# A change to a kernel

A Trainium2 kernel in Tile for eight cores. Each change is traced through the code before it is run; then its result is given, and at the end why.

## The inputs

From the reference program:

~~~python
D_MODEL = 1024
BATCH = 1
SEQ = 512
DEPTH = 1
PLE_DIM = 256
D_MIX = D_MODEL
HEAD_DIM = 64
RMS_EPS = 1e-6
CONV_W = D_MIX // 4
CONV_K = 3
NSA_HEADS = 6
NSA_KV_HEADS = 2
NSA_GROUP = NSA_HEADS // NSA_KV_HEADS
NSA_W = NSA_HEADS * HEAD_DIM
NSA_KV_W = NSA_KV_HEADS * HEAD_DIM
CMP_BLOCK = 32
CMP_STRIDE = 16
SLC_BLOCK = 64
SLC_TOPK = 16
WIN = 512
Q_BLOCK = 128
FORCE_SCORE = 1e4
DIL_PAIRS = ((128, 1), (512, 4), (2048, 16))
DIL_HEADS_PER_PAIR = 2
DIL_HEADS = DIL_HEADS_PER_PAIR * len(DIL_PAIRS)
DIL_W = DIL_HEADS * HEAD_DIM
DIL_BLOCK = 128
IN_SIZES = ((CONV_W,) * 4
            + (NSA_W,) + (NSA_KV_W,) * 6
            + (NSA_HEADS * 3, NSA_W)
            + (DIL_W,) * 4)
D_IN = sum(IN_SIZES)
kernel_name = "hymba_conv_nsa_dilated_hybrid"
_drawn_inputs = setup_float32
def setup_float32(seed: int = 0) -> dict:
    key = jax.random.key(0)
    ks = jax.random.split(key, 13)
    f32 = jnp.float32
    x = jax.random.normal(ks[0], (BATCH, SEQ, D_MODEL), f32)
    p = jax.random.normal(ks[1], (DEPTH, BATCH, SEQ, PLE_DIM), f32)
    norm_mix = 1.0 + 0.05 * jax.random.normal(ks[2], (DEPTH, D_MODEL), f32)
    w_in = jax.random.normal(ks[3], (DEPTH, D_MODEL, D_IN), f32) * D_MODEL ** -0.5
    conv_w = jax.random.normal(ks[4], (DEPTH, CONV_K, CONV_W), f32) * CONV_K ** -0.5
    conv_b = 0.02 * jax.random.normal(ks[5], (DEPTH, CONV_W), f32)
    cmp_pe = 0.5 * jax.random.normal(ks[6], (DEPTH, 2, CMP_BLOCK, HEAD_DIM), f32)
    cmp_w1 = jax.random.normal(ks[7], (DEPTH, 2, CMP_BLOCK * HEAD_DIM, HEAD_DIM), f32) * (CMP_BLOCK * HEAD_DIM) ** -0.5
    cmp_w2 = jax.random.normal(ks[8], (DEPTH, 2, HEAD_DIM, HEAD_DIM), f32) * HEAD_DIM ** -0.5
    w_out = jax.random.normal(ks[9], (DEPTH, D_MIX, D_MODEL), f32) * D_MIX ** -0.5
    w_ple_gate = jax.random.normal(ks[10], (DEPTH, D_MODEL, D_MODEL), f32) * D_MODEL ** -0.5
    w_ple_proj = jax.random.normal(ks[11], (DEPTH, PLE_DIM, D_MODEL), f32) * PLE_DIM ** -0.5
    norm_final = 1.0 + 0.05 * jax.random.normal(ks[12], (D_MODEL,), f32)
    return {"x": x, "p": p, "norm_mix": norm_mix, "w_in": w_in, "conv_w": conv_w,
            "conv_b": conv_b, "cmp_pe": cmp_pe, "cmp_w1": cmp_w1, "cmp_w2": cmp_w2,
            "w_out": w_out, "w_ple_gate": w_ple_gate, "w_ple_proj": w_ple_proj,
            "norm_final": norm_final}
def setup_float32(seed=0):
    import zlib
    import numpy as np
    out = dict(_drawn_inputs(seed))
    spreads = {}
    factors = {'conv_b': 8.0}
    for name, (base, spread) in spreads.items():
        noise = np.random.default_rng([zlib.crc32(name.encode()), seed]).standard_normal(out[name].shape)
        drawn = base * np.exp(spread * noise) if base else spread * noise
        out[name] = __import__('jax').numpy.asarray(drawn.astype(out[name].dtype))
    for name, factor in factors.items():
        out[name] = (out[name] * factor).astype(out[name].dtype)
    return out
def setup_inputs():
    return {k: jnp.asarray(v).astype(jnp.bfloat16) for k, v in setup_float32(0).items()}
~~~

## The kernel

This version passes the check below. Parts that the changes do not touch are left out, as marked.

~~~python
import ml_dtypes
import numpy as np
from concourse import mybir, bass
from concourse.libnrt import ArmIdentity
from concourse.kernels.custom_comms.operand import get_peer_info
BF = mybir.dt.bfloat16
F32 = mybir.dt.float32
I32 = mybir.dt.int32
AF = mybir.ActivationFunctionType
OP = mybir.AluOpType
AX = mybir.AxisListType
ET = mybir.EngineType
NEG = -1.0e30
ENGS = {ET.PE, ET.Activation, ET.DVE, ET.Pool}
EPS = 1e-6
GRP = [list(range(8))]
C_AB, C_AC, C_AH, C_AZ = 0, 256, 512, 768
C_NQ, C_KC, C_VC = 1024, 1408, 1536
C_KV = 1664
C_G, C_NZ = 2176, 2194
C_DQ, C_DK, C_DV, C_DZ = 2578, 2962, 3346, 3730
# ... lines 22 to 25 left out
def bc_mid(ap, n):
    return ap.unsqueeze(1).to_broadcast([ap.shape[0], n] + list(ap.shape[1:]))
def bc_last(ap, n):
    return ap.unsqueeze(len(ap.shape)).to_broadcast(list(ap.shape) + [n])
def silu_rows(c, pool, ps, rs, out, rows=slice(0, 128), nm="z"):
    nc = c.nc
    zh = pool.tile([128, 512], F32, name="zh", tag="zh", bufs=2)
    th = pool.tile([128, 512], F32, name="th", tag="th", bufs=2)
    nc.vector.scalar_tensor_tensor(zh[rows], ps, 0.5, rs, op0=OP.mult, op1=OP.mult)
    nc.scalar.activation(th[rows], zh[rows], AF.Tanh)
    if len(out.shape) == 3:
        v = lambda t: t[rows].rearrange("p (s t) -> p s t", s=8)
        nc.vector.scalar_tensor_tensor(out, v(th), 1.0, v(zh), op0=OP.add, op1=OP.mult)
    else:
        nc.vector.scalar_tensor_tensor(out, th[rows], 1.0, zh[rows], op0=OP.add, op1=OP.mult)
def proj_fm(c, psum, w, c0, m):
    nc = c.nc
    ps = psum.tile([128, 512], F32, name="pp", tag="pp", bufs=4)
    for k in range(8):
        nc.tensor.matmul(ps[0:m], lhsT=w[:, k, c0:c0 + m], rhs=c.xgv[:, k, :], start=(k == 0), stop=(k == 7))
    return ps
# ... lines 47 to 51 left out
def prep(c, psum, pool, krows, w):
    nc = c.nc
    if krows is not None:
        c.ksc = pool.tile([128, 1], F32, name="ksc")
        nc.vector.memset(c.ksc[:], 1.0)
        nc.vector.memset(c.ksc[krows], 0.125)
    gp = psum.tile([128, 16], BF, name="gp", tag="T", bufs=2)
    nc.tensor.transpose(gp[:], c.gr[:], c.ident[0:16, 0:16])
    nc.vector.tensor_copy(c.g16[:], gp[:, 0:8])
    ss = psum.tile([128, 512], F32, name="ss", tag="pp", bufs=4)
    pp = psum.tile([128, 512], F32, name="pp", tag="pp", bufs=4)
    def xg(t0, t1):
        sl = slice(8 * t0, 8 * t1)
        nc.vector.tensor_tensor(c.xg[:, sl].rearrange("p (t k) -> p t k", k=8), c.xT[:, sl].rearrange("p (t k) -> p t k", k=8),
                                bc_mid(c.g16[:], t1 - t0), op=OP.mult)
    def sumsq(t0, t1):
        for k in range(8):
            nc.tensor.matmul(ss[:, t0:t1], lhsT=c.ones[:], rhs=c.sqv[:, k, t0:t1], start=(k == 0), stop=(k == 7))
    def proj(t0, t1):
        for k in range(8):
            nc.tensor.matmul(pp[:, t0:t1], lhsT=w[:, k, :], rhs=c.xgv[:, k, t0:t1], start=(k == 0), stop=(k == 7))
    for q in range(3):
        nc.scalar.activation(c.sq[:, 1024 * q:1024 * q + 1024], c.xT[:, 1024 * q:1024 * q + 1024], AF.Square)
    for q in range(3):
        xg(128 * q, 128 * q + 128)
    nc.vector.tensor_tensor(c.sq[:, 3072:4096], c.xT[:, 3072:4096], c.xT[:, 3072:4096], op=OP.mult)
    xg(384, 512)
    nc.vector.tensor_copy(c.gf32[:], gp[:, 8:16])
    warm(c, psum, 10)
    sumsq(0, 256)
    sumsq(256, 512)
    proj(0, 512)
    c.rs = pool.tile([128, 512], F32, name="rs")
    ln = pool.tile([128, 512], F32, name="ln")
    nc.scalar.activation(ln[:], ss[:], AF.Ln, scale=1.0 / 1024.0, bias=c.eps[:])
    nc.scalar.activation(c.rs[:], ln[:], AF.Exp, scale=-0.5)
    nc.scalar.preload_act_table_set("exp_and_others")
    return pp
def prep_pool(c, pool):
    nc = c.nc
    rsb = pool.tile([1, 512], BF, name="rsb")
    nc.gpsimd.tensor_copy(rsb[:], c.rs[0:1])
    c.rsb = rsb
    for n in range(8):
        nc.gpsimd.tensor_scalar(c.gfd[:, n], c.ident[:], c.gf32[:, n:n + 1], None, op0=OP.mult)
    nc.gpsimd.memset(c.F_in[:], 0.0)
    nc.gpsimd.tensor_copy(c.xown[:], c.xTv[:, :, 64 * c.S:64 * c.S + 64])
def send(c, i):
    src, dst = ((c.K_out, c.K_in), (c.Z_out, c.Z_in), (c.E_out, c.E_in))[i]
    pat = {"rearrange": "R p S f -> S p R f"} if i else {"repeat": "R p f -> S p R f"}
    c.inc = getattr(c, "inc", {})
    c.inc[i] = c.cc.remote_dma_broadcast_einops(dst[:], src[:], remote_sem=c.cc.sems[i], **pat)
def recv(c, i):
    c.cc.wait_inc(c.cc.sems[i], c.inc[i], acquire=[(c.K_in, c.Z_in, c.E_in)[i][:]])
def rstd_tok(c, psum, pool, perms):
    nc = c.nc
    n = len(perms)
    pt = psum.tile([128, 16], F32, name="rt", tag="T", bufs=2)
    for i, sl in enumerate(perms):
        nc.tensor.matmul(pt[:, i:i + 1], lhsT=c.rsb[0:1, sl], rhs=c.ones[0:1, 0:1], start=True, stop=True)
# ... lines 112 to 132 stand in the diff
    for k in range(2):
        nc.tensor.transpose(ptp[:, 64 * k:64 * k + 64], c.pr[:, 128 * k:128 * k + 128], c.ident[0:64, 0:64])
    nc.scalar.copy(c.pT[:], ptp[:].rearrange("p (k t) -> p k t", k=2))
    ppp = psum.tile([128, 8, 64], F32, name="ppp", tag="pp", bufs=4)
    for n in range(8):
        for k in range(2):
            nc.tensor.matmul(ppp[:, n], lhsT=c.wp[:, k, 128 * n:128 * n + 128], rhs=c.pT[:, k], start=(k == 0), stop=(k == 1))
    nc.scalar.activation(c.pph[:], ppp[:], AF.Copy, scale=0.5)
def role_A(c, S):
    g, b = S // 2, S % 2
    nc, tc, ins = c.nc, c.tc, c.ins
    win = ins["w_in"][0].rearrange("(k p) n -> p k n", p=128)
    with tc.sbuf_pool(name="a%d" % S, bufs=1) as pool, tc.psum_pool(name="aps%d" % S, bufs=1) as psum:
        w2 = pool.tile([128, 8, 128], BF, name="wA2")
        w3 = pool.tile([128, 8, 128], BF, name="wA3")
# ... lines 148 to 160 stand in the diff
            nc.gpsimd.memset(cmask[:], NEG)
# ... lines 162 to 176 stand in the diff
            nc.vector.tensor_copy(k1[64:128], kq[0:64])
            nc.vector.tensor_copy(k0[0:64], kq[0:64])
            p3 = proj_fm(c, psum, w3, 0, 128)
            q01 = pool.tile([128, 512], BF, name="q01")
            nc.vector.tensor_tensor(q01[:], p3[:], rs[:], op=OP.mult)
# ... lines 182 to 188 left out
            def stage_S(i):
                n = 128 * (i + 1)
                P = {}
                for h in (2, 0, 1):
                    qt, kt = hq[h]
                    sp = psum.tile([128, 512], F32, name="S", tag="pp", bufs=4)
                    nc.tensor.matmul(sp[:, 0:n], lhsT=qt[:, 128 * i:128 * i + 128], rhs=kt[:, 0:n],
                                     start=True, stop=False)
                    nc.tensor.matmul(sp[:, n - 128:n], lhsT=c.ident[:], rhs=c.tri[:], start=False, stop=True)
                    nm = pool.tile([128, 1], F32, name="nm", tag="nm", bufs=6)
                    nc.vector.tensor_reduce(nm[:], sp[:, 0:n], axis=AX.X, op=OP.max, negate=True)
                    pr = pool.tile([128, 512], BF, name="pr", tag="pr", bufs=12)
                    nc.scalar.activation(pr[:, 0:n], sp[:, 0:n], AF.Exp, bias=nm[:], accum_out=den[:, i, h:h + 1])
                    P[h] = pr
                st[i] = P
            def stage_N(i):
# ... lines 205 to 209 left out
                for h in range(3):
                    ps_ = pool.tile([128, 512], BF, name="ps", tag="ps", bufs=12)
                    nc.vector.tensor_scalar(ps_[:, 0:n], st[i][h][:, 0:n], sc[:, h:h + 1], None, op0=OP.mult)
                    Ps.append(ps_)
                st[i] = Ps
            def stage_T(i):
                n = 128 * (i + 1)
                out = []
                for h in range(3):
                    tp = psum.tile([128, 512], BF, name="T", tag="T" if h < 2 else "pp", bufs=2 if h < 2 else 4)
                    for j in range(i + 1):
                        nc.tensor.transpose(tp[:, 128 * j:128 * j + 128], st[i][h][:, 128 * j:128 * j + 128], c.ident[:])
                    pt = pool.tile([128, 512], BF, name="pt", tag="pt", bufs=12)
                    (nc.vector.tensor_copy if h == 0 else nc.scalar.copy)(pt[:, 0:n], tp[:, 0:n])
                    out.append(pt)
                st[i] = out
# ... lines 226 to 233 stand in the diff
                    if i in own:
# ... lines 235 to 241 stand in the diff
                sa = psum.tile([128, 2, 3, 32], F32, name="sa", tag="O", bufs=2)
                nc.tensor.matmul(sa[:], lhsT=c.ident[:], rhs=cmask[:].unsqueeze(2).to_broadcast([128, 2, 3, 32]), start=True, stop=False, skip_group_check=True)
                for h, (qt, kt) in enumerate(((q01, kc0), (q01, kc1), (kq, kc1))):
                    for ib in range(2):
                        i = 2 * b + ib
                        nc.tensor.matmul(sa[:, ib, h], lhsT=qt[:, 128 * i:128 * i + 128], rhs=kt, start=False,
                                         stop=True, skip_group_check=True)
# ... lines 249 to 252 left out
                nc.vector.tensor_tensor(SCf, saf, bc_last(mx[:], 32), op=OP.subtract)
                st["PC"] = PC = pool.tile([128, 6, 32], F32, name="PC")
                nc.scalar.activation(PC[:], SCf, AF.Exp)
            def cmp_N():
                PC = st["PC"]
                dn = pool.tile([128, 6], F32, name="cdn")
                nc.vector.tensor_reduce(dn[:], PC[:], axis=AX.X, op=OP.add)
# ... lines 260 to 264 left out
                nc.vector.tensor_tensor(PCb[:], PC[:], bc_last(dn[:], 32), op=OP.mult)
# ... lines 266 to 306 left out
def role_C(c, S):
    j = S - 4
    nc, tc, ins = c.nc, c.tc, c.ins
    win = ins["w_in"][0].rearrange("(k p) n -> p k n", p=128)
    def hc(base, p):
        o = base + 64 * (2 * p + j)
        return win[:, :, o:o + 64]
    with tc.sbuf_pool(name="c%d" % S, bufs=1) as pool, tc.psum_pool(name="cps%d" % S, bufs=1) as psum:
        wqk = [pool.tile([128, 8, 128], BF, name="wqk%d" % p) for p in range(3)]
        wv = pool.tile([128, 8, 192], BF, name="wv")
# ... lines 317 to 321 left out
        mdram = nc.inline_tensor(masks.astype(ml_dtypes.bfloat16), name="masks%d" % S)
# ... lines 323 to 325 left out
        wz = pool.tile([128, 8, 128], BF, name="wz")
        for p in range(3):
            eng = nc.sync if p else nc.scalar
            eng.dma_start(out=wqk[p][:, :, 0:64], in_=hc(C_DQ, p))
            eng.dma_start(out=wqk[p][:, :, 64:128], in_=hc(C_DK, p))
        nc.sync.dma_start(out=mB[:], in_=mdram[:, :])
        for p in range(3):
# ... lines 333 to 340 stand in the diff
            p0 = prep(c, psum, pool, slice(64, 128), wqk[0])
# ... lines 342 to 348 stand in the diff
            perm = lambda ap: ap.rearrange("p (c a) -> p a c", c=4)
            nat = lambda ap: ap.rearrange("p (a c) -> p a c", c=4)
            nm = pool.tile([128, 3, 4], F32, name="cnm")
            den = pool.tile([128, 3, 4], F32, name="cden")
            P0 = pool.tile([128, 4, 256], BF, name="P0")
            P12 = pool.tile([128, 2, 4, 128], BF, name="P12")
            def qk_evac(pi, ps):
                q, k = qk[pi]
                nc.vector.tensor_tensor(perm(q[0:64]), nat(ps[0:64]), nat(rs[0:64]), op=OP.mult)
                nc.vector.scalar_tensor_tensor(perm(k[0:64]), nat(ps[64:128]), 0.125, nat(rs[64:128]), op0=OP.mult, op1=OP.mult)
            def S12(pi):
                q, k = qk[pi]
                mm = c.tri[:] if pi == 1 else m4
                sp = psum.tile([128, 4, 128], F32, name="S12", tag="pp", bufs=4)
                for cc in range(4):
                    cs = slice(128 * cc, 128 * cc + 128)
                    nc.tensor.matmul(sp[:, cc], lhsT=q[:, cs], rhs=k[:, cs], start=True, stop=False)
                    nc.tensor.matmul(sp[:, cc], lhsT=c.ident[:], rhs=mm, start=False, stop=True)
                nc.vector.tensor_reduce(nm[:, pi], sp[:], axis=AX.X, op=OP.max, negate=True)
                for cc in range(4):
                    nc.scalar.activation(P12[:, pi - 1, cc], sp[:, cc], AF.Exp, bias=nm[:, pi, cc:cc + 1], accum_out=den[:, pi, cc:cc + 1])
            for ag in range(4):
                src = p0[0:64, 128 * ag:128 * ag + 128].rearrange("p (a c) -> p c a", c=4)
                r_ = rs[0:64, 128 * ag:128 * ag + 128].rearrange("p (a c) -> p c a", c=4)
                nc.vector.tensor_tensor(zq[0:64, :, ag, 32 * ag:32 * ag + 32], src, r_, op=OP.mult)
            nc.vector.scalar_tensor_tensor(k0[0:64], p0[64:128], 0.125, rs[64:128], op0=OP.mult, op1=OP.mult)
            p1 = proj_fm(c, psum, wqk[1], 0, 128)
            qk_evac(1, p1)
            for cc in range(4):
                sp = psum.tile([128, 256], F32, name="S0", tag="pp", bufs=4)
# ... lines 379 to 387 left out
            pz = proj_fm(c, psum, wz, 0, 128)
# ... lines 389 to 415 left out
            for cc in range(4):
                nc.vector.tensor_scalar(Q12[:, 0, cc], P12[:, 0, cc], e[:, 1, cc:cc + 1], None, op0=OP.mult)
                nc.scalar.activation(Q12[:, 1, cc], P12[:, 1, cc], AF.Copy, scale=e[:, 2, cc:cc + 1])
            for cc in range(4):
                nc.vector.tensor_scalar(Q0[:, cc], P0[:, cc], e[:, 0, cc:cc + 1], None, op0=OP.mult)
            V0 = pool.tile([128, 4, 64], BF, name="V0")
            nc.vector.tensor_tensor(V0[:], pva[:], bc_last(rsT[:, 0:4], 64), op=OP.mult)
            V12 = pool.tile([128, 4, 128], BF, name="V12")
            nc.vector.tensor_tensor(V12[:], pvb[:], bc_last(rsT[:, 4:8], 128), op=OP.mult)
            s2_pre(c, psum)
            PT0 = pool.tile([128, 2, 4, 128], BF, name="PT0")
            PT12 = pool.tile([128, 2, 512], BF, name="PT12")
            def tr12(pi):
                tp = psum.tile([128, 512], BF, name="T", tag="T", bufs=2)
                for cc in range(4):
                    nc.tensor.transpose(tp[:, 128 * cc:128 * cc + 128], Q12[:, pi, cc], c.ident[:])
                (nc.scalar.copy if pi else nc.vector.tensor_copy)(PT12[:, pi], tp[:])
            def tr0(s):
                tp = psum.tile([128, 512], BF, name="T0", tag="pp", bufs=4)
                for cc in range(4):
                    nc.tensor.transpose(tp[:, 128 * cc:128 * cc + 128], Q0[:, cc, 128 * s:128 * s + 128], c.ident[:])
                (nc.vector.tensor_copy if s else nc.scalar.copy)(PT0[:, s], tp[:].rearrange("p (c a) -> p c a", c=4))
            tr12(1)
# ... lines 439 to 444 stand in the diff
            for cc in range(4):
                cs = slice(128 * cc, 128 * cc + 128)
                nc.tensor.matmul(o01[64:128, cs], lhsT=V12[:, cc, 0:64], rhs=PT12[:, 0, cs], start=True, stop=True)
            for ag in range(4):
                a = slice(32 * ag, 32 * ag + 32)
                if ag > 0:
                    nc.tensor.matmul(ov[:, :, a], lhsT=V0[:, ag - 1], rhs=PT0[:, 0, :, a], start=True, stop=False)
# ... lines 452 to 572 stand in the diff
    with tc.psum_pool(name="ps2%d" % S, bufs=1) as ps2, tc.sbuf_pool(name="s2%d" % S, bufs=1) as sp, \
            tc.manual_schedule(engines={ET.PE, ET.Activation, ET.DVE}):
# ... lines 575 to 581 stand in the diff
                for n in range(4 * hf, 4 * hf + 4):
                    nc.tensor.matmul(phs[hf][:, n - 4 * hf], lhsT=c.wo[:, k, 128 * n:128 * n + 128], rhs=y, start=False,
                                     stop=(last and k == ks[-1][0]), skip_group_check=True)
        def dummy(n):
            for _ in range(n):
                nc.tensor.matmul(pt3[0][:], lhsT=c.ones[:], rhs=c.ones2[:], start=True, stop=True)
        send(c, 1)
# ... lines 589 to 609 stand in the diff
        wo_mm(1, late, True)
        h2b = sp.tile([128, 8, 64], BF, name="h2b")
        nc.scalar.copy(h2b[:, 0:4], phs[0][:])
        nc.vector.tensor_copy(h2b[:, 4:8], phs[1][:])
        h2p = sp.tile([128, 8, 64], BF, name="h2p")
        nc.vector.tensor_tensor(h2p[:, 0:4], phs[0][:], c.pph[:, 0:4], op=OP.add)
        nc.vector.tensor_tensor(h2p[:, 4:8], phs[1][:], c.pph[:, 4:8], op=OP.add)
        h3 = sp.tile([128, 8, 64], BF, name="h3")
        sq3 = sp.tile([128, 8, 64], BF, name="sq3")
        th = sp.tile([128, 8, 64], BF, name="th2")
        pgs = [ps2.tile([128, 2, 64], F32, name="pg%d" % q, tag="pg%d" % q, bufs=1) for q in range(4)]
        for kh in range(2):
            for q in range(4):
                for i in range(2):
                    n = 2 * q + i
                    for k in range(4 * kh, 4 * kh + 4):
                        nc.tensor.matmul(pgs[q][:, i], lhsT=c.wg[:, k, 128 * n:128 * n + 128], rhs=h2b[:, k],
                                         start=(k == 0 and i == 0), stop=(k == 7), skip_group_check=True)
        for q in range(4):
            nc.scalar.activation(th[:, 2 * q:2 * q + 2], pgs[q][:], AF.Tanh, scale=0.5)
        nc.scalar.preload_act_table_set("natural_log_exp_and_others")
        def g1(q):
            s = slice(2 * q, 2 * q + 2)
# ... lines 633 to 659 left out
def kernel(tc, ins, outs):
    nc = tc.nc
    c = Ctx()
    c.nc, c.tc, c.ins = nc, tc, ins
    out = outs[0]
    pid = nc.partition_id()
    with tc.sbuf_pool(name="common", bufs=1) as pool:
# ... lines 667 to 669 left out
        c.xTv, c.xgv, c.sqv = [t[:].rearrange("p (t k) -> p k t", k=8) for t in (c.xT, c.xg, c.sq)]
# ... lines 671 to 674 left out
        xv = ins["x"][0].rearrange("t (k p) -> (t k) p", p=128)
# ... lines 676 to 678 left out
        nc.gpsimd.dma_start(out=c.gr[0:8], in_=ins["norm_mix"][0].rearrange("(k p) -> k p", p=128))
        nc.gpsimd.dma_start(out=c.gr[8:16], in_=ins["norm_final"].rearrange("(k p) -> k p", p=128))
        c.pr = pool.tile([64, 256], BF, name="pr")
        c.pT = pool.tile([128, 2, 64], BF, name="pT")
        c.pph = pool.tile([128, 8, 64], BF, name="pph")
        c.wo = pool.tile([128, 8, 1024], BF, name="wo")
        c.wg = pool.tile([128, 8, 1024], BF, name="wg")
        c.wp = pool.tile([128, 2, 1024], BF, name="wp")
        c.xown = pool.tile([128, 8, 64], BF, name="xown")
# ... lines 688 to 698 stand in the diff
        c.ones = c.ones2[:, 0:128]
        c.one32 = pool.tile([1, 1], F32, name="one32")
        c.eps = pool.tile([128, 1], F32, name="eps")
        nc.vector.memset(c.ones2[:], 1.0)
        nc.vector.memset(c.one32[:], 1.0)
        nc.vector.memset(c.eps[:], EPS)
        zt = pool.tile([128, 2304], F32, name="zt")
        nc.vector.memset(zt[:], 0.0)
        c.zt = zt[:].bitcast(BF)
        nc.gpsimd.memset(c.K_out[:], 0.0)
        nc.gpsimd.memset(c.ident[:], 1.0)
        nc.gpsimd.affine_select(out=c.ident[:], in_=c.ident[:], pattern=[[-1, 128]], compare_op=OP.is_equal, fill=0.0, base=0, channel_multiplier=1)
        nc.gpsimd.memset(c.tri[:], NEG)
        nc.gpsimd.affine_select(out=c.tri[:], in_=c.tri[:], pattern=[[1, 128]], compare_op=OP.is_ge, fill=0.0, base=-1, channel_multiplier=-1)
        with tc.psum_pool(name="ps0", bufs=1) as ps0:
# ... lines 714 to 716 left out
        with tc.collective(replica_groups=GRP, shared_outs=[c.E_in[:], c.Z_in[:], c.K_in[:]], sems=3) as c.cc:
            for arm in tc.Switch(7 - pid, 8):
                S = c.S = 7 - arm
                if S < 4:
# ... lines 721 to 728 stand in the diff
        nc.scalar.dma_start(out=ov[0, :, 0], in_=F_out[0:64])
        nc.scalar.dma_start(out=ov[1, :, 0], in_=F_out[64:128])
        with tc.collective(replica_groups=GRP, shared_outs=[F_in], sems=1) as cc:
            (recv,) = cc.sems
            place = {a.logical: a.pa for a in (ArmIdentity(k, n=128) for k in range(128))}
            for arm in tc.SwitchCoreId([ET.Pool, ET.SP], n=128):
                r = arm.logical % 8
                pas = [place[arm.logical - r + q] for q in range(8)]
                if r:
                    peer = get_peer_info(arm.pa, pas[0])
                    cc.remote_dma(F_in[:, r], F_out[:], remote_sem=recv, pid=peer.peer_pid, routing_id=peer.peer_routing_id,
                                  dma_engine_mask=peer.peer_dma_mask)
                else:
                    cc.wait_entry_barrier(synchronizes=[F_in])
                    cc.wait_inc(recv, sum(get_peer_info(pas[q], pas[0]).peer_dma_mask.bit_count() for q in range(1, 8)), acquire=[F_in])
                    for h in range(2):
                        nc.sync.dma_start(out=ov[h, :, 1:8], in_=F_in[64 * h:64 * h + 64, 1:8])
~~~

## The check

Each version is built for the chip and then run in the instruction-level simulator with its race detector on. The run must end, and the outputs must be finite and agree with the reference within bounds. A version can fail by a data race, a semaphore race, a deadlock, NaN or inf, wrong values, a read of memory that it has not written, or a refusal by the build. The simulator fills memory that was never written with NaN and refuses most reads of bytes that still belong to an earlier tile. Tile gives a tile its slot at its first write; tiles of one tag take their slots in the order in which the code first writes them, while other ready work may be reordered; a deadlock over slots is found when the kernel is built.

## Change 1, to the kernel above

~~~diff
--- before.py
+++ after.py
@@ -112,21 +112,22 @@
     rsT = pool.tile([128, n], F32, name="rsT")
     nc.vector.tensor_copy(rsT[:], pt[:, 0:n])
     return rsT
-def s2_prefetch(c, eng, part):
+def s2_prefetch(c, part):
+    dma = c.nc.sync.dma_start
     wo = c.ins["w_out"][0]
     wg = c.ins["w_ple_gate"][0].rearrange("(k p) n -> p k n", p=128)
     if part == 0:
-        eng.dma_start(out=c.pr[:], in_=c.ins["p"][0, 0])
-        eng.dma_start(out=c.wp[:], in_=c.ins["w_ple_proj"][0].rearrange("(k p) n -> p k n", p=128))
-        return
-    eng.dma_start(out=c.wo[:, 6:8, :], in_=wo[0:256, :].rearrange("(j r) n -> r j n", j=2))
-    eng.dma_start(out=c.wo[0:64, 2:4, :], in_=wo[640:768, :].rearrange("(j r) n -> r j n", j=2))
-    eng.dma_start(out=c.wo[64:128, 2:4, :], in_=wo[768:896, :].rearrange("(j r) n -> r j n", j=2))
-    eng.dma_start(out=c.wo[0:64, 4:6, :], in_=wo[256:640, :].rearrange("(g r) n -> r g n", g=2)[128:192])
-    eng.dma_start(out=c.wo[64:128, 4:6, :], in_=wo[896:1024, :].rearrange("(j r) n -> r j n", j=2))
-    eng.dma_start(out=c.wo[:, 0:2, :], in_=wo[256:640, :].rearrange("(g r) n -> r g n", g=2)[0:128])
-    for q in range(4):
-        eng.dma_start(out=c.wg[:, 2 * q:2 * q + 2, :], in_=wg[:, 2 * q:2 * q + 2, :])
+        dma(out=c.pr[:], in_=c.ins["p"][0, 0])
+        dma(out=c.wp[:], in_=c.ins["w_ple_proj"][0].rearrange("(k p) n -> p k n", p=128))
+    elif part == 1:
+        dma(out=c.wo[:, 6:8, :], in_=wo[0:256, :].rearrange("(j r) n -> r j n", j=2))
+        dma(out=c.wo[0:64, 3:5, :], in_=wo[640:768, :].rearrange("(j r) n -> r j n", j=2))
+        dma(out=c.wo[64:128, 3:5, :], in_=wo[768:896, :].rearrange("(j r) n -> r j n", j=2))
+        dma(out=c.wo[:, 5, :], in_=wo[896:1024, :])
+        dma(out=c.wo[:, 0:3, :], in_=wo[256:640, :].rearrange("(j r) n -> r j n", j=3))
+    else:
+        for q in range(4):
+            dma(out=c.wg[:, 2 * q:2 * q + 2, :], in_=wg[:, 2 * q:2 * q + 2, :])
 def s2_pre(c, psum):
     nc = c.nc
     ptp = psum.tile([128, 128], BF, name="ptp", tag="T", bufs=2)
@@ -148,13 +149,18 @@
         wv = pool.tile([128, 8, 73], BF, name="wAv")
         ks = C_KV + 256 * b + 64 * g
         q0 = C_NQ + 192 * g
+        qa, qb = (q0, q0 + 128) if g == 0 else (q0 + 64, q0)
         nc.scalar.dma_start(out=w2[:, :, 0:64], in_=win[:, :, ks:ks + 64])
-        nc.scalar.dma_start(out=w2[:, :, 64:128], in_=win[:, :, q0 + 128:q0 + 192])
-        nc.scalar.dma_start(out=w3[:], in_=win[:, :, q0:q0 + 128])
+        nc.scalar.dma_start(out=w2[:, :, 64:128], in_=win[:, :, qb:qb + 64])
+        nc.scalar.dma_start(out=w3[:], in_=win[:, :, qa:qa + 128])
         nc.sync.dma_start(out=wv[:, :, 0:64], in_=win[:, :, ks + 128:ks + 192])
-        nc.sync.dma_start(out=wv[:, :, 64:73], in_=win[:, :, C_G + 9 * g:C_G + 9 * g + 9])
-        s2_prefetch(c, nc.sync, 0)
-        s2_prefetch(c, nc.sync, 1)
+        if g == 0:
+            nc.sync.dma_start(out=wv[:, :, 64:73], in_=win[:, :, C_G:C_G + 9])
+        else:
+            nc.sync.dma_start(out=wv[:, :, 64:70], in_=win[:, :, C_G + 12:C_G + 18])
+            nc.sync.dma_start(out=wv[:, :, 70:73], in_=win[:, :, C_G + 9:C_G + 12])
+        for part in range(3):
+            s2_prefetch(c, part)
         with tc.manual_schedule(engines=ENGS):
             send(c, 0)
             cmask = pool.tile([128, 2, 32], BF, name="cmask")
@@ -162,15 +168,20 @@
             for ib in range(2):
                 nc.gpsimd.affine_select(out=cmask[:, ib], in_=cmask[:, ib], pattern=[[16, 32]], compare_op=OP.is_ge,
                                         fill=0.0, base=30 - 128 * (2 * b + ib), channel_multiplier=-1)
-            K = c.K_in[:, 6 + g]
-            kc0, kc1 = K[:, 0:32], K[:, 32:64]
-            vz = K[0:96, 64:256].rearrange("p (h n) -> p h n", h=3)
+            kc0, kc1 = c.zt[:, 1344:1376], c.zt[:, 1376:1408]
+            vz = c.zt[0:96, 1152:1344].rearrange("p (h n) -> p h n", h=3)
+            R3 = slice(64 * g, 64 * g + 64)
             p2 = prep(c, psum, pool, slice(0, 64), w2)
             rs = c.rs
             prep_pool(c, pool)
             nc.gpsimd.memset(c.Z_out[:], 0.0)
-            nc.gpsimd.memset(c.E_out[64:128, :, 64:128], 0.0)
+            nc.gpsimd.memset(c.E_out[64 - 64 * g:128 - 64 * g, :, 64:128], 0.0)
             recv(c, 0)
+            nc.gpsimd.tensor_copy(kc0[0:64], c.K_in[0:64, 7, 32 * g:32 * g + 32])
+            nc.gpsimd.tensor_copy(kc1[64:128], c.K_in[64:128, 7, 32 * g:32 * g + 32])
+            for h in range(3):
+                r = slice(32 * h, 32 * h + 32)
+                nc.gpsimd.tensor_copy(vz[r, h], c.K_in[r, 7, 64 + 64 * g:128 + 64 * g])
             kq = pool.tile([128, 512], BF, name="kq")
             nc.vector.scalar_tensor_tensor(kq[:], p2[:], c.ksc[:], rs[:], op0=OP.mult, op1=OP.mult)
             k0, k1 = c.zt[:, 0:512], c.zt[:, 512:1024]
@@ -226,8 +237,7 @@
             def stage_O(i):
                 o = psum.tile([128, 256], F32, name="O", tag="O", bufs=2)
                 for h in range(3):
-                    r0 = 64 if h == 1 else 0
-                    dst = o[r0:r0 + 64, 0:128] if h < 2 else o[0:64, 128:256]
+                    dst = o[64 * h:64 * h + 64, 0:128] if h < 2 else o[R3, 128:256]
                     for j in range(i + 1):
                         nc.tensor.matmul(dst, lhsT=V[:, j], rhs=st[i][h][:, 128 * j:128 * j + 128],
                                          start=(j == 0), stop=(j == i and i not in own))
@@ -235,7 +245,7 @@
                         nc.tensor.matmul(dst, lhsT=vz[0:96, h], rhs=st["pcT"][0:96, (i - 2 * b) * 128:(i - 2 * b) * 128 + 128],
                                          start=False, stop=True)
                 (nc.scalar.copy if i in own else nc.vector.tensor_copy)(c.E_out[:, 2 * i:2 * i + 2, 0:64], o[:, 0:128].rearrange("p (s t) -> p s t", s=2))
-                nc.scalar.copy(c.E_out[0:64, 2 * i:2 * i + 2, 64:128], o[0:64, 128:256].rearrange("p (s t) -> p s t", s=2))
+                nc.scalar.copy(c.E_out[R3, 2 * i:2 * i + 2, 64:128], o[R3, 128:256].rearrange("p (s t) -> p s t", s=2))
             SC = pool.tile([128, 2, 3, 32], F32, name="SC")
             SCf = SC[:].rearrange("p i h n -> p (i h) n")
             def cmp_S():
@@ -333,8 +343,8 @@
             nc.sync.dma_start(out=wv[:, :, 64 * p:64 * p + 64], in_=hc(C_DV, p))
         for p in range(2):
             nc.sync.dma_start(out=wz[:, :, 64 * p:64 * p + 64], in_=hc(C_DZ, p))
-        s2_prefetch(c, nc.sync, 0)
-        s2_prefetch(c, nc.sync, 1)
+        for part in range(3):
+            s2_prefetch(c, part)
         with tc.manual_schedule(engines=ENGS):
             zq = c.zt[:, 0:2048].rearrange("p (c g a) -> p c g a", c=4, g=4)
             send(c, 0)
@@ -342,7 +352,7 @@
             rs = c.rs
             prep_pool(c, pool)
             nc.gpsimd.memset(c.Z_out[:], 0.0)
-            nc.gpsimd.memset(c.E_out[0:64, :, 64:128], 0.0)
+            nc.gpsimd.memset(c.E_out[64 - 64 * j:128 - 64 * j, :, 64:128], 0.0)
             recv(c, 0)
             k0 = c.zt[:, 2048:2560]
             qk = [None] + [(c.zt[:, o:o + 512], c.zt[:, o + 512:o + 1024]) for o in (2560, 3584)]
@@ -439,6 +449,7 @@
             tr12(0)
             tr0(1)
             tr0(0)
+            R3 = slice(64 * j, 64 * j + 64)
             o01 = psum.tile([128, 512], F32, name="o01", tag="O", bufs=2)
             o2 = psum.tile([128, 512], F32, name="o2", tag="O", bufs=2)
             ov = o01[0:64].rearrange("p (c a) -> p c a", c=4)
@@ -452,121 +463,156 @@
                 nc.tensor.matmul(ov[:, :, a], lhsT=V0[:, ag], rhs=PT0[:, 1, :, a], start=(ag == 0), stop=True)
             for cc in range(4):
                 cs = slice(128 * cc, 128 * cc + 128)
-                nc.tensor.matmul(o2[64:128, cs], lhsT=V12[:, cc, 64:128], rhs=PT12[:, 1, cs], start=True, stop=True)
+                nc.tensor.matmul(o2[R3, cs], lhsT=V12[:, cc, 64:128], rhs=PT12[:, 1, cs], start=True, stop=True)
             dst = lambda rr, m0: c.E_out[rr, :, m0:m0 + 64].rearrange("p s (a c) -> p c s a", c=4)
             src = lambda o_, rr: o_[rr].rearrange("p (c s a) -> p c s a", c=4, s=8)
             zv = szA[:].rearrange("p (s a c) -> p c s a", s=8, c=4)
             al = slice(0, 128)
-            nc.scalar.copy(dst(slice(64, 128), 64), src(o2, slice(64, 128)))
+            nc.scalar.copy(dst(R3, 64), src(o2, R3))
             nc.vector.tensor_tensor(dst(al, 0), src(o01, al), zv, op=OP.mult)
-def role_D(c, S):
-    j = S - 6
+def role_V(c, S):
     nc, tc, ins = c.nc, c.tc, c.ins
     win = ins["w_in"][0].rearrange("(k p) n -> p k n", p=128)
     with tc.sbuf_pool(name="d%d" % S, bufs=1) as pool, tc.psum_pool(name="dps%d" % S, bufs=1) as psum:
         W = {}
-        def load(nm_, eng, *parts):
-            W[nm_] = t = pool.tile([128, 8, 128], BF, name="w" + nm_)
-            for o, base, n in parts:
-                eng.dma_start(out=t[:, :, o:o + n], in_=win[:, :, base:base + n])
-        load("ac", nc.scalar, (0, C_AC + 128 * j, 128))
-        load("kcv", nc.scalar, (0, C_KC + 64 * j, 64), (64, C_VC + 64 * j, 64))
-        load("ah", nc.sync, (0, C_AH + 128 * j, 128))
+        for nm_, eng, base in (("ac", nc.scalar, C_AC), ("ah", nc.scalar, C_AH), ("az", nc.sync, C_AZ), ("ab", nc.sync, C_AB)):
+            W[nm_] = pool.tile([128, 8, 256], BF, name="w" + nm_)
+            eng.dma_start(out=W[nm_][:], in_=win[:, :, base:base + 256])
+        cvr = pool.tile([4, 256], BF, name="cvr")
+        nc.sync.dma_start(out=cvr[0:3], in_=ins["conv_w"][0])
+        nc.sync.dma_start(out=cvr[3:4], in_=ins["conv_b"])
+        s2_prefetch(c, 0)
+        s2_prefetch(c, 1)
+        s2_prefetch(c, 2)
+        zo = c.Z_out[:].rearrange("p s (m t) -> p s m t", m=4)
+        v3 = lambda t: t[:].rearrange("p (s t) -> p s t", s=8)
+        with tc.manual_schedule(engines=ENGS):
+            send(c, 0)
+            us = [pool.tile([128, 514], BF, name="u%d" % j) for j in range(2)]
+            for u in us:
+                nc.gpsimd.memset(u[:, 0:2], 0.0)
+            def mul(ps, nm_):
+                t = pool.tile([128, 512], BF, name=nm_, tag=nm_, bufs=2)
+                nc.vector.tensor_tensor(t[:], ps[:], c.rs[:], op=OP.mult)
+                return t
+            pac = prep(c, psum, pool, None, W["ac"][:, :, 0:128])
+            rs = c.rs
+            ac = mul(pac, "ac")
+            cv = pool.tile([128, 2, 4], F32, name="cv")
+            cvd = pool.tile([128, 2, 3, 128], BF, name="cvd")
+            szs = []
+            ys = []
+            for j in range(2):
+                pah = proj_fm(c, psum, W["ah"], 128 * j, 128)
+                if j == 0:
+                    for jj in range(2):
+                        pcv = psum.tile([128, 4], BF, name="pcv", tag="T", bufs=2)
+                        nc.tensor.transpose(pcv[:], cvr[:, 128 * jj:128 * jj + 128], c.ident[0:4, 0:4])
+                        nc.vector.tensor_copy(cv[:, jj], pcv[:])
+                        for i in range(3):
+                            nc.gpsimd.tensor_scalar(cvd[:, jj, i], c.ident[:], cv[:, jj, i:i + 1], None, op0=OP.mult)
+                    prep_pool(c, pool)
+                    nc.gpsimd.memset(c.E_out[:], 0.0)
+                    nc.gpsimd.memset(zo[:, :, 2:4], 0.0)
+                    recv(c, 0)
+                ah = mul(pah, "ah")
+                nc.vector.tensor_tensor(us[j][:, 2:514], ac[:], ah[:], op=OP.mult)
+                if j == 0:
+                    pac = proj_fm(c, psum, W["ac"], 128, 128)
+                    ac = mul(pac, "ac")
+            for j in range(2):
+                paz = proj_fm(c, psum, W["az"], 128 * j, 128)
+                sz = pool.tile([128, 512], F32, name="sz%d" % j)
+                silu_rows(c, pool, paz[:], rs[:], sz[:])
+                py = psum.tile([128, 512], F32, name="py", tag="O", bufs=2)
+                for i in range(3):
+                    nc.tensor.matmul(py[:], lhsT=cvd[:, j, i], rhs=us[j][:, i:i + 512], start=(i == 0), stop=(i == 2))
+                y = pool.tile([128, 512], BF, name="y%d" % j)
+                nc.vector.scalar_tensor_tensor(y[:], py[:], cv[:, j, 3:4], sz[:], op0=OP.add, op1=OP.mult)
+                ys.append(y)
+            for j in range(2):
+                pab = proj_fm(c, psum, W["ab"], 128 * j, 128)
+                ab = mul(pab, "ab")
+                nc.vector.tensor_tensor(zo[:, :, j], v3(ab), v3(ys[j]), op=OP.mult)
+            s2_pre(c, psum)
+def role_K(c, S):
+    nc, tc, ins = c.nc, c.tc, c.ins
+    win = ins["w_in"][0].rearrange("(k p) n -> p k n", p=128)
+    with tc.sbuf_pool(name="d%d" % S, bufs=1) as pool, tc.psum_pool(name="dps%d" % S, bufs=1) as psum:
+        wk = pool.tile([128, 8, 256], BF, name="wk")
+        wz = pool.tile([128, 8, 512], BF, name="wz")
         cw1 = pool.tile([128, 32, 64], BF, name="cw1")
         pen = pool.tile([32, 2, 64], BF, name="pen")
-        cvr = pool.tile([4, 128], BF, name="cvr")
         cw2 = pool.tile([128, 128], BF, name="cw2")
+        nc.scalar.dma_start(out=wk[:], in_=win[:, :, C_KC:C_KC + 256])
+        for kv in range(2):
+            nc.scalar.dma_start(out=cw1[64 * kv:64 * kv + 64], in_=ins["cmp_w1"][0, kv].rearrange("(l e) o -> e l o", e=64))
         nc.sync.dma_start(out=pen[:], in_=ins["cmp_pe"][0].rearrange("v l e -> l v e"))
-        for kv in range(2):
-            nc.sync.dma_start(out=cw1[64 * kv:64 * kv + 64], in_=ins["cmp_w1"][0, kv].rearrange("(l e) o -> e l o", e=64))
-        nc.sync.dma_start(out=cvr[0:3], in_=ins["conv_w"][0][:, 128 * j:128 * j + 128])
-        nc.sync.dma_start(out=cvr[3:4], in_=ins["conv_b"][:, 128 * j:128 * j + 128])
-        load("az", nc.sync, (0, C_AZ + 128 * j, 128))
+        nc.sync.dma_start(out=wz[:, :, 0:384], in_=win[:, :, C_NZ:C_NZ + 384])
         for h in range(2):
             nc.sync.dma_start(out=cw2[0:64, 64 * h:64 * h + 64], in_=ins["cmp_w2"][0, 0])
         nc.sync.dma_start(out=cw2[64:128, 0:64], in_=ins["cmp_w2"][0, 1])
-        load("z", nc.sync, (0, C_NZ + 192 * j, 128))
-        load("z2", nc.sync, (0, C_NZ + 192 * j + 128, 64), (64, C_DZ + 64 * (4 + j), 64))
-        load("ab", nc.sync, (0, C_AB + 128 * j, 128))
-        s2_prefetch(c, nc.sync, 0)
-        s2_prefetch(c, nc.sync, 1)
-        zo = c.Z_out[:].rearrange("p s (m t) -> p s m t", m=3)
+        nc.sync.dma_start(out=wz[:, :, 384:512], in_=win[:, :, C_DZ + 256:C_DZ + 384])
+        s2_prefetch(c, 0)
+        s2_prefetch(c, 1)
+        zo = c.Z_out[:].rearrange("p s (m t) -> p s m t", m=4)
         with tc.manual_schedule(engines=ENGS):
-            u = pool.tile([128, 514], BF, name="u")
-            nc.gpsimd.memset(u[:, 0:2], 0.0)
-            hk = c.zt[0:64, 1024:1056]
-            hv = c.zt[:, 1056:1152].rearrange("p (h n) -> p h n", h=3)
-            kc0, kc1 = c.K_out[:, 0:32], c.K_out[:, 32:64]
-            vz = c.K_out[0:96, 64:256].rearrange("p (h n) -> p h n", h=3)
-            pac = prep(c, psum, pool, None, W["ac"])
-            rs = c.rs
-            ac = pool.tile([128, 512], BF, name="ac")
-            nc.vector.tensor_tensor(ac[:], pac[:], rs[:], op=OP.mult)
-            p1 = proj_fm(c, psum, W["kcv"], 0, 128)
-            KC = pool.tile([128, 16, 34], BF, name="KC")
-            nc.vector.tensor_tensor(KC[:, :, 1:33], p1[:].rearrange("p (n j) -> p j n", j=16),
-                                    rs[:].rearrange("p (n j) -> p j n", j=16), op=OP.mult)
-            pe = psum.tile([128, 32], BF, name="peT", tag="T", bufs=2)
-            nc.tensor.transpose(pe[:], pen[:].rearrange("l v e -> l (v e)"), c.ident[0:32, 0:32])
-            nc.scalar.copy(KC[:, :, 0], pe[:, 0:16])
-            nc.scalar.copy(KC[:, :, 33], pe[:, 16:32])
-            pcv = psum.tile([128, 4], BF, name="pcv", tag="T", bufs=2)
-            nc.tensor.transpose(pcv[:], cvr[:], c.ident[0:4, 0:4])
-            cv = pool.tile([128, 4], F32, name="cv")
-            nc.vector.tensor_copy(cv[:], pcv[:])
-            cvd = pool.tile([128, 3, 128], BF, name="cvd")
-            for i in range(3):
-                nc.gpsimd.tensor_scalar(cvd[:, i], c.ident[:], cv[:, i:i + 1], None, op0=OP.mult)
-            pah = proj_fm(c, psum, W["ah"], 0, 128)
-            ah = pool.tile([128, 512], BF, name="ah")
-            nc.vector.tensor_tensor(ah[:], pah[:], rs[:], op=OP.mult)
+            hk = c.zt[0:64, 1024:1088].rearrange("p (g n) -> p g n", g=2)
+            hv = c.zt[:, 1088:1280].rearrange("p (g h n) -> p g h n", g=2, h=3)
+            wkv = wk[:].rearrange("p k (v g e) -> p k v g e", v=2, g=2)
+            KC = pool.tile([128, 16, 2, 34], BF, name="KC")
+            for g in range(2):
+                if g == 0:
+                    p1 = prep(c, psum, pool, None, wkv[:, :, :, 0])
+                    rs = c.rs
+                else:
+                    p1 = psum.tile([128, 512], F32, name="pp", tag="pp", bufs=4)
+                    for k in range(8):
+                        nc.tensor.matmul(p1[:], lhsT=wkv[:, k, :, g], rhs=c.xgv[:, k, :], start=(k == 0), stop=(k == 7))
+                    pe = psum.tile([128, 32], BF, name="peT", tag="T", bufs=2)
+                    nc.tensor.transpose(pe[:], pen[:].rearrange("l v e -> l (v e)"), c.ident[0:32, 0:32])
+                    nc.scalar.copy(KC[:, :, :, 0], bc_last(pe[:, 0:16], 2))
+                    nc.scalar.copy(KC[:, :, :, 33], bc_last(pe[:, 16:32], 2))
+                nc.vector.tensor_tensor(KC[:, :, g, 1:33], p1[:].rearrange("p (n j) -> p j n", j=16),
+                                        rs[:].rearrange("p (n j) -> p j n", j=16), op=OP.mult)
             pcs = []
             for kv in range(2):
                 r = slice(64 * kv, 64 * kv + 64)
-                pc = psum.tile([128, 64], F32, name="pc%d" % kv, tag="O", bufs=2)
+                pc = psum.tile([128, 2, 64], F32, name="pc%d" % kv, tag="O", bufs=2)
                 for l in range(32):
                     if l < 16:
-                        nc.tensor.matmul(pc[r, 0:32], lhsT=cw1[r, l], rhs=KC[r, l, 0:32], start=(l == 0), stop=False, skip_group_check=True)
+                        nc.tensor.matmul(pc[r, :, 0:32], lhsT=cw1[r, l], rhs=KC[r, l, :, 0:32], start=(l == 0), stop=False, skip_group_check=True)
                     else:
-                        nc.tensor.matmul(pc[r, 1:33], lhsT=cw1[r, l], rhs=KC[r, l - 16, 2:34], start=False, stop=(l == 31), skip_group_check=True)
+                        nc.tensor.matmul(pc[r, :, 1:33], lhsT=cw1[r, l], rhs=KC[r, l - 16, :, 2:34], start=False, stop=(l == 31), skip_group_check=True)
                 pcs.append(pc)
-            zc = pool.tile([128, 31], F32, name="czc")
-            tcn = pool.tile([128, 31], F32, name="ctn")
+            pz = proj_fm(c, psum, wz, 0, 128)
+            zc = pool.tile([128, 2, 31], F32, name="czc")
+            tcn = pool.tile([128, 2, 31], F32, name="ctn")
             for kv in range(2):
                 r, pc = slice(64 * kv, 64 * kv + 64), pcs[kv]
-                nc.vector.tensor_scalar(zc[r], pc[r, 1:32], pc[r, 0:1], pc[r, 32:33], op0=OP.add, op1=OP.add)
+                nc.vector.tensor_scalar(zc[r], pc[r, :, 1:32], pc[r, 0, 0:1], pc[r, 0, 32:33], op0=OP.add, op1=OP.add)
             nc.scalar.activation(tcn[:], zc[:], AF.Tanh, scale=0.5)
-            nc.vector.scalar_tensor_tensor(hk[:, 0:31], tcn[0:64], 1.0, zc[0:64], op0=OP.add, op1=OP.mult)
-            nc.vector.scalar_tensor_tensor(hv[64:128, :, 0:31], bc_mid(tcn[64:128], 3), 1.0, bc_mid(zc[64:128], 3), op0=OP.add, op1=OP.mult)
-            nc.vector.tensor_tensor(u[:, 2:514], ac[:], ah[:], op=OP.mult)
-            paz = proj_fm(c, psum, W["az"], 0, 128)
-            pk = psum.tile([128, 32], F32, name="pk", tag="O", bufs=2)
-            nc.tensor.matmul(pk[:], lhsT=cw2[0:64], rhs=hk, start=True, stop=True)
-            nc.vector.tensor_scalar(kc0[0:64], pk[0:64], 0.0625, None, op0=OP.mult)
-            nc.vector.tensor_scalar(kc1[64:128], pk[64:128], 0.0625, None, op0=OP.mult)
-            pvc = psum.tile([128, 64], F32, name="pvc", tag="O", bufs=2)
-            nc.tensor.matmul(pvc[0:96], lhsT=hv[64:128].rearrange("p h n -> p (h n)"), rhs=cw2[64:128, 0:64], start=True, stop=True)
-            for h in range(3):
-                nc.scalar.activation(vz[32 * h:32 * h + 32, h], pvc[32 * h:32 * h + 32], AF.Copy, scale=0.5)
+            nc.vector.scalar_tensor_tensor(hk[:, :, 0:31], tcn[0:64], 1.0, zc[0:64], op0=OP.add, op1=OP.mult)
+            for g in range(2):
+                nc.vector.scalar_tensor_tensor(hv[64:128, g, :, 0:31], bc_mid(tcn[64:128, g], 3), 1.0, bc_mid(zc[64:128, g], 3), op0=OP.add, op1=OP.mult)
+            pk = psum.tile([128, 64], F32, name="pk", tag="O", bufs=2)
+            nc.tensor.matmul(pk[:], lhsT=cw2[0:64], rhs=hk.rearrange("p g n -> p (g n)"), start=True, stop=True)
+            pvc = psum.tile([128, 2, 64], F32, name="pvc", tag="O", bufs=2)
+            for g in range(2):
+                nc.tensor.matmul(pvc[0:96, g], lhsT=hv[64:128, g].rearrange("p h n -> p (h n)"), rhs=cw2[64:128, 0:64], start=True, stop=True)
+            nc.vector.tensor_scalar(c.K_out[:, 0:64], pk[:], 0.0625, None, op0=OP.mult)
+            nc.scalar.activation(c.K_out[0:96, 64:192], pvc[0:96].rearrange("p g e -> p (g e)"), AF.Copy, scale=0.5)
             send(c, 0)
+            gate = pool.tile([1, 64], BF, name="gate")
+            nc.sync.dma_start(out=gate[:], in_=c.K_out[0:1, 0:64])
+            s2_prefetch(c, 2)
             prep_pool(c, pool)
             nc.gpsimd.memset(c.E_out[:], 0.0)
             recv(c, 0)
-            sz = pool.tile([128, 512], F32, name="sz")
-            silu_rows(c, pool, paz[:], rs[:], sz[:])
-            pz = proj_fm(c, psum, W["z"], 0, 128)
             silu_rows(c, pool, pz[:], rs[:], zo[:, :, 0])
-            py = psum.tile([128, 512], F32, name="py", tag="pp", bufs=4)
-            for i in range(3):
-                nc.tensor.matmul(py[:], lhsT=cvd[:, i], rhs=u[:, i:i + 512], start=(i == 0), stop=(i == 2))
-            y = pool.tile([128, 512], BF, name="y")
-            nc.vector.scalar_tensor_tensor(y[:], py[:], cv[:, 3:4], sz[:], op0=OP.add, op1=OP.mult)
-            pz2 = proj_fm(c, psum, W["z2"], 0, 128)
-            silu_rows(c, pool, pz2[:], rs[:], zo[:, :, 2])
-            pab = proj_fm(c, psum, W["ab"], 0, 128)
-            ab = pool.tile([128, 512], BF, name="ab")
-            nc.vector.tensor_tensor(ab[:], pab[:], rs[:], op=OP.mult)
-            nc.vector.tensor_tensor(zo[:, :, 1], ab[:].rearrange("p (s t) -> p s t", s=8), y[:].rearrange("p (s t) -> p s t", s=8), op=OP.mult)
+            for m in range(1, 4):
+                pz = proj_fm(c, psum, wz, 128 * m, 128)
+                silu_rows(c, pool, pz[:], rs[:], zo[:, :, m])
             s2_pre(c, psum)
 def s2(c, S):
     nc, tc = c.nc, c.tc
@@ -575,7 +621,7 @@
         phs = [ps2.tile([128, 4, 64], F32, name="ph%d" % hf) for hf in range(2)]
         for n in range(8):
             nc.tensor.matmul(phs[n // 4][:, n % 4], lhsT=c.ident[:], rhs=c.xown[:, n], start=(n % 4 == 0), stop=False, skip_group_check=True)
-        Zv = c.Z_in[:].rearrange("p r (m t) -> p r m t", m=3)
+        Zv = c.Z_in[:].rearrange("p r (m t) -> p r m t", m=4)
         pt3 = [ps2.tile([128, 2, 128], F32, name="pt3%d" % i) for i in range(2)]
         def wo_mm(hf, ks, last=False):
             for k, y in ks:
@@ -589,21 +635,25 @@
         recv(c, 1)
         send(c, 2)
         recv(c, 2)
-        early = [(6, Zv[:, 6, 1]), (7, Zv[:, 7, 1])]
+        early = [(6, Zv[:, 6, 0]), (7, Zv[:, 6, 1])]
         dummy(4 if S < 6 else 24)
         wo_mm(0, early)
         wo_mm(1, early)
         dummy(8 if S < 6 else 12)
         Ev = c.E_in[:].rearrange("p r (m t) -> p r m t", m=2)
         t0 = sp.tile([128, 2, 2, 64], BF, name="t0")
-        cm1 = sp.tile([128, 2, 64], BF, name="cm1")
-        h01 = sp.tile([128, 2, 64], BF, name="h01")
+        h02 = sp.tile([128, 2, 64], BF, name="h02")
+        h15 = sp.tile([128, 2, 64], BF, name="h15")
         nc.vector.tensor_tensor(t0[:], Ev[:, 0:4:2, 0:2], Ev[:, 1:4:2, 0:2], op=OP.add)
-        nc.vector.tensor_tensor(cm1[64:128], Ev[64:128, 4:6, 1], Zv[64:128, 6:8, 2], op=OP.mult)
-        nc.vector.tensor_tensor(cm1[0:64], t0[0:64, :, 1], Zv[0:64, 6:8, 2], op=OP.mult)
-        nc.vector.tensor_tensor(h01[:], t0[:, :, 0], Zv[:, 6:8, 0], op=OP.mult)
-        direct = [(2, Ev[:, 4, 0]), (3, Ev[:, 5, 0])]
-        late = [(4, cm1[:, 0]), (5, cm1[:, 1]), (0, h01[:, 0]), (1, h01[:, 1])]
+        nc.vector.tensor_tensor(h02[:], t0[:, :, 0], Zv[:, 7, 0:3:2], op=OP.mult)
+        for i in range(2):
+            r = slice(64 * i, 64 * i + 64)
+            nc.vector.tensor_tensor(h15[r, 0], t0[r, i, 1], Zv[r, 7, 1], op=OP.mult)
+        for i in range(2):
+            r = slice(64 * i, 64 * i + 64)
+            nc.vector.tensor_tensor(h15[r, 1], Ev[r, 4 + i, 1], Zv[r, 7, 3], op=OP.mult)
+        direct = [(3, Ev[:, 4, 0]), (4, Ev[:, 5, 0])]
+        late = [(0, h02[:, 0]), (2, h02[:, 1]), (1, h15[:, 0]), (5, h15[:, 1])]
         wo_mm(0, direct)
         wo_mm(1, direct)
         wo_mm(0, late, True)
@@ -688,11 +738,11 @@
         c.E_out = pool.tile([128, 8, 128], BF, name="E_out")
         c.F_in = pool.tile([128, 2048], F32, name="F_in")
         c.F_out = pool.tile([128, 512], BF, name="F_out")
-        c.Z_out = pool.tile([128, 8, 192], BF, name="Z_out")
-        c.Z_in = pool.tile([128, 8, 192], BF, name="Z_in")
+        c.Z_out = pool.tile([128, 8, 256], BF, name="Z_out")
+        c.Z_in = pool.tile([128, 8, 256], BF, name="Z_in")
         c.E_in = pool.tile([128, 8, 128], BF, name="E_in")
-        c.K_out = pool.tile([128, 256], BF, name="K_out")
-        c.K_in = pool.tile([128, 8, 256], BF, name="K_in")
+        c.K_out = pool.tile([128, 192], BF, name="K_out")
+        c.K_in = pool.tile([128, 8, 192], BF, name="K_in")
         c.ident = pool.tile([128, 128], BF, name="ident")
         c.tri = pool.tile([128, 128], BF, name="tri")
         c.ones2 = pool.tile([128, 256], BF, name="ones2")
@@ -721,8 +771,10 @@
                     role_A(c, S)
                 elif S < 6:
                     role_C(c, S)
+                elif S == 6:
+                    role_V(c, S)
                 else:
-                    role_D(c, S)
+                    role_K(c, S)
                 s2(c, S)
         F_out, F_in = c.F_out, c.F_in[:].bitcast(BF).rearrange("p (r f) -> p r f", r=8)
         ov = out[0].rearrange("(r t) (h n) -> h t r n", r=8, h=2)
~~~

### Trace

1. Hunks in order.
- `s2_prefetch`: three parts, all on `nc.sync`; new row placement in `c.wo`.
- `role_A` loads: `qa`, `qb` and the gate columns 64:73 of `wv` depend on `g`.
- `role_A` compressed keys: `kc0`, `kc1`, `vz` move from `K_in` into `c.zt`, filled by Pool copies from slot 7; `R3`; `E_out` memset half.
- `stage_O`: the third head goes to `R3`.
- `role_C`: prefetch parts, memset half, `o2[R3]`.
- `role_D` splits into `role_V` (S=6, conv) and `role_K` (S=7, compression plus z gates).
- `s2`: `m=4`, new operands `h02`, `h15`, new chunk numbers.
- `kernel`: Z tiles 256 wide, K tiles 192 wide; dispatch.

2. Does every `c.wo` chunk get the rows its operand carries? Chunks 6,7 take w_out rows 0:256. Chunks 0:3 take 256:640, so NSA heads (0,1), (2,3), (4,5). Chunk 3 takes 640:704 below and 768:832 above; chunk 4 takes 704:768 and 832:896. Chunk 5 takes 896:1024. All eight chunks are written on all 128 partitions. Every role calls parts 0, 1 and 2; `role_K` calls part 2 later, after the `gate` DMA. `gate` reads `K_out[0:1, 0:64]`, which was memset and then written, and only reads beside the send's read. Coverage is complete.

3. Head order in `role_A`. For g=0, `qa=q0` gives heads 0,1 and `qb=q0+128` gives head 2. For g=1, `qa=q0+64` gives heads 4,5 and `qb=q0` gives head 3. Gates for g=1: `C_G+12:C_G+18` (heads 4,5) in 64:70 and `C_G+9:C_G+12` (head 3) in 70:73, the same order. The third head lands in `R3`: rows 0:64 for head 2, 64:128 for head 3. Consumer: `h02` multiplies t0[g,0] by `Zv[:, 7, 0:3:2]`, m=0 (heads 0,1) and m=2 (heads 4,5). `h15[r,0]` takes rows 64i from group i and m=1 (heads 2,3). `late` pairs them with chunks 0, 2, 1. The order agrees.

4. Dilated heads. `hc` selects head 2p+j. S=4: o01 has heads 0 and 2, matching chunk 3; S=5 has 1 and 3, matching chunk 4; o2 holds 4+j at rows 64j. `h15[r,1]` uses `Ev[r, 4+i, 1]` and `Zv[r,7,3]`, where `wz[384:512]` is `C_DZ+256` onward, heads 4,5. Chunk 5 is 896:1024. Consistent.

5. Are all `E_out` and `Z_out` bytes written before their sends? A: the copies fill 0:64 on 128 rows and `R3` in 64:128; the memset on `64 - 64 * g` fills the other half (64:128 for g=0, 0:64 for g=1). C is the same with j. V: `E_out` whole; `zo[:, :, 2:4]` memset, m=0,1 written in the last loop. K: `E_out` whole, m=0..3 by silu. A and C zero `Z_out`. No unwritten byte.

6. Compression layout in `role_K`. `wk` holds 256 columns as (v g e). For g=0 `prep` takes `w[:, k, :]` of a [128,8,2,64] view: a [128,2,64] stationary operand, steps 128 and 1, 128 columns. Is that legal? The Trainium skill's SBUF page describes an operand as one start address with step/count pairs after the partition dimension, so the strided pattern is expressible; whether the builder accepts a two-level stationary pattern is a small residual doubt. Output rows 0:64 are keys and 64:128 values.

7. `KC[:, :, g, 1:33]` is [128,16,32], matching p1's view. Column 0 and column 33 get the pe halves, broadcast [128,16,2], for both g. All 34 columns are written before the `pc` matmuls. l=0 writes `pc[r,:,0:32]` with start; l=16 first writes column 32, whose bit the start cleared, so it overwrites, as the skill's PSUM page states for a matmul without `first_mm`; l=31 ends. zc = columns 1:32 plus columns 0 and 32 from g=0, the same constants for both groups. One PSUM tensor input with two pointer scalars; pointers do not count toward the one-input limit.

8. `hk` covers zt[0:64,1024:1088], `hv` zt[64:128,1088:1280]; column n=31 remains zero from the memset. pk[p,32g+n] has both row halves because cw2 repeats w2. pvc rows 32h+n, columns (g,e); two start matmuls share a bank but with disjoint columns, and start clears bits only, so g=0 data stays. `K_out[:,0:64]` and `[0:96,64:192]` fit 192.

9. `role_A` reads `K_in[0:64,7,32g:...]` into kc0 and rows 64:128 into kc1; `vz[r,h]` from rows 32h, columns 64+64g. Shapes [64,32] and [32,64] agree, SBUF only, legal on Pool. zt ranges: vz 1152:1344, kc0 1344:1376, kc1 1376:1408; k0,k1 use 0:1024. Other rows are zero from `c.zt`. Could the copies precede arrival? `recv(c, 0)` acquires `K_in` and stands before them; Tile tracks the tile reads and the later PE reads of zt. Lines 182 to 188 and 266 to 306 are left out, so another use of zt or of the name `K` there cannot be checked.

10. `stage_O`, g=1: h=2 writes rows 64:128 of the bank whose h=1 group has ended, since h is the outer loop; its start clears only bits. For g=0 the same with h=0. i=0 has one matmul per head, i=3 four plus the vz term if own. Closed.

11. `role_V` trip by trip. j=0: pac from `prep`, ah, us[0], then the second pac; j=1: ah, us[1]. `ac`, `ah`, `ab` have two slots each. Both `pcv` tiles leave through DVE copies before the next use of tag T. PSUM: pp 4, T 2, O 2 = 8 banks. cvr is [4,256], sliced per jj, both DMAs before the transposes. zo m=0,1 meet `early` chunks 6,7 from slot 6.

12. `role_K` slots: pc0, pc1 fill O; pk and pvc need both freed by the zc reads, issued before. pz waits in one of four pp slots until its silu. No cycle: K's send precedes its recv, and no other core's recv gates K's send. All eight roles send index 0 once; `c.inc[0]` follows the call.

13. Space: common tiles grow by 1024+1024-128-1024 = 896 bytes per partition; V's weights are 16 KiB against 14 KiB plus cw1's 4 KiB before. Small.

14. No fault follows from the printed lines. The riskiest new access is `role_A`'s Pool read of slot 7 of `K_in`, closed by `recv(c, 0)` before it; the two-level `lhsT` in `prep` is the remaining build doubt. The forecast is a pass.

Verdict before the run: it passes the check (chance of passing: 77 in 100).

### Result

The version was refused by the build.

~~~text
AssertionError: matmul: the stationary operand (lhsT) lowers to [[2048, 128], [128, 2], [1, 64]], which must be a [K, M] pattern with exactly one free dimension (got 3 dims including the partition dim); slice or rearrange lhsT so its free dims merge (the compiler back end: "RHS AP can only have one free dimension")
~~~

## Trying a fix

Step 6 named this doubt: `wkv[:, :, :, 0]` gives `prep` the refused stationary pattern, [128, 2] then [1, 64], and the `lhsT=wkv[:, k, :, g]` for g=1 has the same slip. A repair must make each group's 128 columns contiguous; loading `wk` in (g v e) order cures both. A second fault stands behind it: with that order alone, the build refuses a `DRamTensorHandle` given as `in_`. Arm 0 is S=7, so `role_K` is built before `role_V`, where the change turned `ins["conv_b"][:, 128 * j:128 * j + 128]` into the bare `ins["conv_b"]`. Every other printed DMA source is indexed, sliced or rearranged. The source has to be an access pattern, which `[:, :]` supplies over the same 256 values.

~~~diff
--- before.py
+++ after.py
@@ -481,5 +481,5 @@
         cvr = pool.tile([4, 256], BF, name="cvr")
         nc.sync.dma_start(out=cvr[0:3], in_=ins["conv_w"][0])
-        nc.sync.dma_start(out=cvr[3:4], in_=ins["conv_b"])
+        nc.sync.dma_start(out=cvr[3:4], in_=ins["conv_b"][:, :])
         s2_prefetch(c, 0)
         s2_prefetch(c, 1)
@@ -545,5 +545,8 @@
         pen = pool.tile([32, 2, 64], BF, name="pen")
         cw2 = pool.tile([128, 128], BF, name="cw2")
-        nc.scalar.dma_start(out=wk[:], in_=win[:, :, C_KC:C_KC + 256])
+        for g in range(2):
+            for v, base in enumerate((C_KC, C_VC)):
+                o = 128 * g + 64 * v
+                nc.scalar.dma_start(out=wk[:, :, o:o + 64], in_=win[:, :, base + 64 * g:base + 64 * g + 64])
         for kv in range(2):
             nc.scalar.dma_start(out=cw1[64 * kv:64 * kv + 64], in_=ins["cmp_w1"][0, kv].rearrange("(l e) o -> e l o", e=64))
@@ -560,14 +563,14 @@
             hk = c.zt[0:64, 1024:1088].rearrange("p (g n) -> p g n", g=2)
             hv = c.zt[:, 1088:1280].rearrange("p (g h n) -> p g h n", g=2, h=3)
-            wkv = wk[:].rearrange("p k (v g e) -> p k v g e", v=2, g=2)
+            wkv = wk[:].rearrange("p k (g m) -> p k g m", g=2)
             KC = pool.tile([128, 16, 2, 34], BF, name="KC")
             for g in range(2):
                 if g == 0:
-                    p1 = prep(c, psum, pool, None, wkv[:, :, :, 0])
+                    p1 = prep(c, psum, pool, None, wkv[:, :, 0])
                     rs = c.rs
                 else:
                     p1 = psum.tile([128, 512], F32, name="pp", tag="pp", bufs=4)
                     for k in range(8):
-                        nc.tensor.matmul(p1[:], lhsT=wkv[:, k, :, g], rhs=c.xgv[:, k, :], start=(k == 0), stop=(k == 7))
+                        nc.tensor.matmul(p1[:], lhsT=wkv[:, k, g], rhs=c.xgv[:, k, :], start=(k == 0), stop=(k == 7))
                     pe = psum.tile([128, 32], BF, name="peT", tag="T", bufs=2)
                     nc.tensor.transpose(pe[:], pen[:].rearrange("l v e -> l (v e)"), c.ident[0:32, 0:32])
~~~

Each `lhsT` is now 128 columns of step 1, with keys on output rows 0:64 and values on 64:128 as before. Four DMAs fill all 256 columns of `wk`, no tile grows, and the bias source is a [1, 256] access pattern that matches `cvr[3:4]`. Both refusals stopped the build early, so a later fault in `role_V`, in the `K_in` copies or in a left-out use of `zt` may still show. A pass is likelier. Chance of passing: 76 in 100.

The patched version passed the check.

The run confirms that the `wk` order and the `conv_b` slice together pass the check; the patched version was not run on a chip. The patch cures both faults and keeps the whole change; it gives up one `wk` load for four smaller ones. No printed run shows the refusal of a `DRamTensorHandle` that the try reports, nor tests the `conv_b` hunk alone. The try asks for more than the message does when it says that a repair must make each group's columns contiguous: one free dimension is enough, and contiguous columns are one way to get it.

## Why change 1 failed

Outside `perf_mode=DoubleRow`, a stationary operand must lower, once its free dims merge, to a [K, M] pattern with exactly one free dimension; the rule comes from the build's message. Before the change each `role_D` core loaded 64 key and 64 value columns of one group side by side in `W["kcv"]`, so `proj_fm` took 128 contiguous columns. The second rule, which rests on the try's report and not on a printed message, is that a DMA source must be an access pattern, not a bare tensor handle; the old column slice of `conv_b` supplied one.

On a chip. The build refuses this version, so no program exists and nothing reaches a chip.

The trace in hindsight. Step 6 computed the deciding operand correctly: "a [128,2,64] stationary operand, steps 128 and 1, 128 columns". It then leaned on the SBUF page's general description of an operand as a start address with step/count pairs, and left only "a small residual doubt". That encoding does not settle how many free dimensions the builder lets a stationary operand have. The printed code offered a warning: the weight slices passed as `lhsT` in the other roles are contiguous column runs, and `hv[64:128, g]` is flattened by `rearrange("p h n -> p (h n)")`, which merges because h steps by 32 over 32 columns. A v step of 128 over 64 columns cannot merge.

Step 14 named this as the remaining build doubt, yet forecast a pass. Step 11 looked at `cvr` for its size, its slices and the order of its DMAs, and not at the form of the source `ins["conv_b"]`, which had lost its index when the change dropped the column slice.

To carry over. When a regrouped weight slice becomes `lhsT`, write out its step and count per dimension and check that the free dimensions merge into one; a pattern that is expressible for an operand in general is not thereby accepted as stationary. When a change drops a slice from a DMA source, check that what remains is still an access pattern.
